# A change to a kernel

A Trainium2 kernel in Tile. Each change is traced through the code before it is run; then its result is given, and at the end why.

## The inputs

From the reference program:

~~~python
D_MODEL = 1024
BATCH = 1
SEQ = 512
DEPTH = 1
CHUNK = 64
N_META = 16
N_HEADS = 8
HEAD_DIM = 64
V_HEAD_DIM = 2 * HEAD_DIM
ATT_QK = N_HEADS * 2 * HEAD_DIM
ATT_V = N_HEADS * V_HEAD_DIM
CONV_CH = D_MODEL
CONV_K = 31
D_FF = 2816
FFN_CONV_K = 3
QB = 128
NEG_INF = -1e30
IN_COLS = 2 * ATT_QK + ATT_V + 2 * CONV_CH + 2 * D_MODEL
MIX_W = D_MODEL
MLSTM_HEADS = 4
MLSTM_DH = 3 * D_MODEL // 32
MLSTM_W = MLSTM_HEADS * MLSTM_DH
LRU_BLOCKS = 6
LRU_BW = D_MODEL // 16
LRU_W = LRU_BLOCKS * LRU_BW
LRU_CONV = 4
RG_C = 8.0
ATT_HEADS = 4
ATT_DH = D_MODEL // 16
ATT_W = ATT_HEADS * ATT_DH
IDX_HEADS = 4
IDX_DIM = 64
TOPK_MAX = 256
Q_BLOCK = CHUNK
D_FF_2 = 11 * D_MODEL // 4
FFN_CONV = 3
EPS = 1e-6
IN_SPLITS = (MLSTM_W, MLSTM_W, MLSTM_W, MLSTM_W, MLSTM_HEADS, MLSTM_HEADS,
             LRU_W, LRU_W,
             ATT_W, ATT_W, ATT_W, IDX_HEADS * IDX_DIM, IDX_DIM, IDX_HEADS)
D_IN = sum(IN_SPLITS)
_drawn_inputs = setup_inputs
def setup_inputs(seed=0):
    out = dict(first_inputs(seed))
    for name, value in second_inputs(seed + 1).items():
        if name != "x":
            out[name + "_2"] = value
    return out
def setup_inputs(seed=0):
    import zlib
    import numpy as np
    out = dict(_drawn_inputs(seed))
    spreads = {}
    factors = {'conv_ln_b': 3.434,
     'b_igate_2': 64.0,
     'b_fgate_2': 22.488,
     'lru_b_a_2': 59.626,
     'lru_b_x_2': 23.119,
     'ffn_conv_b_2': 6.942}
    for name, (base, spread) in spreads.items():
        noise = np.random.default_rng([zlib.crc32(name.encode()), seed]).standard_normal(out[name].shape)
        drawn = base * np.exp(spread * noise) if base else spread * noise
        out[name] = __import__('jax').numpy.asarray(drawn.astype(out[name].dtype))
    for name, factor in factors.items():
        out[name] = (out[name] * factor).astype(out[name].dtype)
    return out
~~~

## The kernel

This version passes the check below. Parts that the changes do not touch are left out, as marked.

~~~python
from contextlib import ExitStack
import concourse.bass as bass
import concourse.tile as tile
from concourse import mybir
from concourse.masks import make_identity
from concourse._compat import with_exitstack
F32 = mybir.dt.float32
F32R = mybir.dt.float32r
BF = mybir.dt.bfloat16
I32 = mybir.dt.int32
AF = mybir.ActivationFunctionType
ALU = mybir.AluOpType
AX = mybir.AxisListType
ADD, SUB, MUL, MAX, MIN = ALU.add, ALU.subtract, ALU.mult, ALU.max, ALU.min
P = 128
D = 1024
KD = D // P
SEQ = 512
NMETA = 16
NT = SEQ + NMETA
Q0 = NMETA - 2
NQ = NT - Q0
FF = 2816
KF = FF // P
CK = 31
# ... lines 26 to 39 left out
TABLES = {AF.Exp: 0, AF.Tanh: 0, AF.Silu: 1, AF.Gelu_apprx_tanh: 2, AF.Sqrt: 3}
# ... lines 41 to 91 left out
class Lane:
    def __init__(self, b, eng, act):
        self.b, self.eng, self.act, self.t, self.table = b, eng, act, 0.0, None
    def cost(self, name, outs, ins, func):
# ... lines 96 to 98 left out
        if self.act:
            c = (0.05 if ps else 0.093) + n * 0.833e-3 + 0.093 * (cols + len(outs) - 1)
            tb = TABLES.get(func)
# ... lines 102 to 125 left out
class Build:
# ... lines 127 to 135 left out
        self.wp = pool("wp", 3)
# ... lines 137 to 142 left out
        self.V, self.S = Lane(self, tc.nc.vector, False), Lane(self, tc.nc.scalar, True)
        self.units1 = units1()
        self.tasks, self.bg, self.feed = [], [], None
# ... lines 146 to 151 left out
    def due(self, *aps):
        return max(self.model.ready(self.model.blocks(a)) for a in aps) - self.pe - self.SLACK
# ... lines 154 to 182 left out
    def nm(self, s):
        self.n += 1
        return f"{s}_{self.n}"
    def slot(self, dt=F32):
        return self.act.tile([P, 2, NT], dt, name=self.nm("act"), tag="act")
    def flat(self, n, dt=F32):
        return self.slot(dt).rearrange("p a n -> p (a n)")[:, :n]
    def psum(self, width, bufs, at_width=1024):
# ... lines 191 to 193 left out
        pool = self.tc.tile_pool(name=f"ps{width}", bufs=2, space=bass.MemoryType.PSUM, reuse_waits="tile")
# ... lines 195 to 197 left out
        return self.reuse("mm", 2, self.ps.tile([P, self.width], F32, name=self.nm("mm"), tag="mm"))
# ... lines 199 to 213 left out
        t = self.ps.tile([P, self.at_width], F32, name=self.nm("at"), tag=f"at{i}", bufs=1)
# ... lines 215 to 228 left out
    def sm(self, cols, tag, dt=F32, bufs=None):
        return self.small.tile([P, cols], dt, name=self.nm(tag), tag=tag, bufs=bufs)
# ... lines 231 to 235 left out
    def mm(self, out, lhsT, rhs, start=True, stop=True):
        n = free(rhs)
        if rhs.dtype == F32:
            c = max(0.213, n * 4 / 2400)
        elif rhs.dtype == F32R:
            c = max(0.107, n / 2400 + 0.003)
        else:
            c = max(0.03, n / 2400)
        self.pe_op(c, out, [lhsT, rhs])
        self.nc.tensor.matmul(out, lhsT, rhs, start=start, stop=stop)
# ... lines 246 to 265 left out
    def load_params(self):
# ... lines 267 to 275 left out
        for name, r in self.PARAMS:
            ap = io[name]
            flat = ap.rearrange("a b -> (a b)") if len(ap.shape) == 2 else (
# ... lines 279 to 289 left out
        i, pt = yield from self.at_get()
# ... lines 291 to 294 left out
    def col(self, name, j, n=1):
        o = self.off[name] + j
        return self.par[:, o : o + n]
# ... lines 298 to 301 left out
        V = self.V
# ... lines 303 to 310 left out
        V = self.V
# ... lines 312 to 316 left out
        V.tensor_tensor(a, y, y, op=MUL)
        V.scalar_tensor_tensor(a, a, -0.5, v, op0=MUL, op1=MUL)
        V.scalar_tensor_tensor(y, a, 1.5, y, op0=ADD, op1=MUL)
# ... lines 320 to 324 left out
        V = self.V
        d, z, z2, s = self.sm(n, "l1d"), self.sm(n, "l1z"), self.sm(n, "l1q"), self.sm(n, "l1s")
        V.tensor_scalar(d, y, 2.0, None, op0=ADD)
        V.reciprocal(d, d)
        V.tensor_tensor(z, y, d, op=MUL)
        V.tensor_tensor(z2, z, z, op=MUL)
# ... lines 331 to 334 left out
        V.tensor_tensor(s, s, z2, op=MUL)
        V.scalar_tensor_tensor(out, s, 2.0, z, op0=ADD, op1=MUL)
# ... lines 337 to 342 left out
        i, pt = yield from self.at_get(first)
# ... lines 344 to 349 left out
        i, pt = yield from self.at_get(first)
# ... lines 351 to 373 left out
        self.S.activation(h, src, AF.Copy, scale=wcol)
# ... lines 375 to 378 left out
        for kind, j in self.units1:
# ... lines 380 to 382 left out
        for nme in ("w_conv_out", "w_out"):
# ... lines 384 to 418 left out
        raw = self.reuse("raw", 3, self.wp.tile([P, 1024], F32, name=self.nm("raw"), tag="raw"))
# ... lines 420 to 487 left out
    def load_x(self):
        nc, io, V, S = self.nc, self.io, self.V, self.S
# ... lines 490 to 493 left out
        xt = [self.flat(D) for _ in range(5)]
        xs = [self.flat(D) for _ in range(5)]
        v = self.sm(5, "xv")
        V.memset(v, 1.0)
        at = (1, 2, 3, 4, 0)
        w8 = self.flat(P)
# ... lines 500 to 520 left out
        def scale(ts, r, g):
            c = slice(512 * g, 512 * g + 512)
# ... lines 523 to 531 left out
        def square(t):
            S.activation(xs[t][: rows[t]], xt[t][: rows[t]], AF.Square, accum_out=v[: rows[t], at[t] : at[t] + 1])
        def prepare():
            S.activation(self.sm(1, "yw"), v[:, 0:1], AF.Sqrt)
# ... lines 536 to 539 left out
            for t in range(4):
# ... lines 541 to 544 left out
                if t == 0:
                    r = yield from inverse(0, 2)
                    for g in range(2):
                        scale((4, 0), r, g)
            r = yield from inverse(2, 3)
            scale((1, 2, 3), r, 0)
# ... lines 551 to 554 left out
            for j in range(2):
                S.activation(self.res[j][:, 0:512], rawv(j), AF.Copy)
            yield self.due(xs[3][:, 0:512])
            yield 4.0
            scale((1, 2, 3), r, 1)
            for j in range(2, 4):
                S.activation(self.res[j][:, 0:512], rawv(j), AF.Copy)
        def parts(p):
            for j in range(p, KD, 2):
# ... lines 564 to 567 left out
                n = self.slot(F32R)
# ... lines 569 to 574 left out
        def raw():
# ... lines 576 to 579 left out
            for j in range(4):
                S.activation(self.res[j][:, 512:], pr[:, j * NMETA : (j + 1) * NMETA], AF.Copy)
            self.at_put(i)
            for j in range(4, KD):
# ... lines 584 to 587 left out
                S.activation(self.res[j], pr[:, :NT], AF.Copy)
# ... lines 589 to 594 left out
        pt = self.mm_ps()
# ... lines 596 to 598 left out
    def lam_col(self):
        nc, io, V = self.nc, self.io, self.V
        t = self.flat(256)[0:1].rearrange("p (a n) -> p a n", n=64)
        for i, nme in enumerate(("lambda_q1", "lambda_k1", "lambda_q2", "lambda_k2")):
            nc.sync.dma_start(t[:, i, :], io[nme])
        pr = self.flat(128)[0:1].rearrange("p (a n) -> p a n", n=64)
        s = self.const.tile([1, 2], F32, name="lams")
        d = self.const.tile([1, 1], F32, name="lamd")
        self.nlam = self.const.tile([P, 1], F32, name="nlam")
        def go():
            V.tensor_tensor(pr[:, 0], t[:, 0], t[:, 1], op=MUL)
            V.tensor_tensor(pr[:, 1], t[:, 2], t[:, 3], op=MUL)
            V.tensor_reduce(s, pr, axis=AX.X, op=ADD)
            yield self.due(s)
            self.S.activation(s, s, AF.Exp)
            yield self.due(s)
            V.tensor_tensor(d, s[:, 1:2], s[:, 0:1], op=SUB)
            V.tensor_scalar(d, d, -(0.8 - 0.6), None, op0=ADD)
            yield self.due(d)
            i, pt = yield from self.at_get()
            self.mm(pt[:, 0:1], self.ones[0:1, :], d)
# ... lines 620 to 636 stand in the diff
            ops.append(lambda: V.tensor_tensor(csum, csum, a, op=ADD))
        return ops
    def attention(self, tp, h, qk, vs, ctx):
# ... lines 640 to 655 stand in the diff
                for m in range(2):
                    mm(pt[:, 512 * m : 512 * m + L], q(m), k(m, 0, L))
                if i == 0:
                    for m in range(2):
                        mm(pt[0:2, 512 * m + 256 : 512 * m + 272], qT[64 * m : 64 * m + 64, 0:2], k(m, 0, 16))
                yield self.due(pt)
                V.memset(pair(pt)[0:64, :, L - 64 : L], NEG)
                if i == 0:
# ... lines 664 to 671 stand in the diff
                self.at_put(i_at)
            else:
                for m in range(2):
                    i_at, pt = yield from self.at_get()
                    mm(pt[:, 248:512], q(m), k(m, 0, 264), True, True)
# ... lines 677 to 684 stand in the diff
            return e, l
        def first():
            for i in range(4):
                while i >= used[0] + 2:
                    yield 0.2
                made.append((yield from softmax(i)))
# ... lines 691 to 697 stand in the diff
            yield self.due(pt)
            S.activation(vt[:, :512], pt[:, :512], AF.Copy)
# ... lines 700 to 712 stand in the diff
                yield self.due(a)
                i_at, pt = yield from self.at_get()
                for t in range(i + 1):
# ... lines 716 to 722 stand in the diff
            def values(i, i_at, pt, aT):
                o = pt[:, 640:768]
# ... lines 725 to 731 stand in the diff
                S.activation(o_sb[:, 1, i * P : (i + 1) * P], ob, AF.Square, accum_out=ss0[:, i : i + 1])
                self.at_put(i_at)
            V.tensor_copy(v16[:, h, :], vt[0:16, 0:P])
            V.tensor_copy(th16[:, h, :], sg[:, 0:2])
            for i in range(4):
                while len(made) <= i:
                    yield 0.1
                e, l = made[i]
                yield self.due(e, l)
                weigh(i, e, l)
                tpos = yield from turn(i, e[:, 0, :])
# ... lines 743 to 757 stand in the diff
                tr(pt[:, i * P : (i + 1) * P], o_sb[:, 1, i * P : (i + 1) * P])
            yield self.due(pt)
            S.activation(o_sb[:, 0, :512], pt[:, :512], AF.Copy, scale=w8)
            self.at_put(i_at)
            yield self.due(o_sb)
            V.scalar_tensor_tensor(ya[:, 2:NQ], sg[:, 2:NQ], 1.0, o_sb[:, 0, :512], op0=ADD, op1=MUL)
        return first(), second()
    def first_queries(self, ctx, xa, yav):
        nc, V, S, mm, tr = self.nc, self.V, self.S, self.mm, self.tr
        sx, v16, th16, w8, _ = ctx
        c = self.const
        mx = c.tile([2, 16], F32, name="xmx")
        s3 = sx.rearrange("p h m k -> p (h m) k")
# ... lines 771 to 777 stand in the diff
        V.tensor_reduce(xl2, s3, axis=AX.X, op=ADD)
        V.reciprocal(xl, xl)
        V.tensor_scalar(xl[:, :, 1], xl[:, :, 1], self.nlam[0:2], None, op0=MUL)
        V.tensor_tensor(s3, s3, xl2[:, :, None].to_broadcast([2, 16, 16]), op=MUL)
        V.tensor_tensor(xa, sx[:, :, 0, :], sx[:, :, 1, :], op=ADD)
        yield self.due(xa)
        i_at, pt = yield from self.at_get()
# ... lines 785 to 792 left out
        for h in range(8):
            mm(po[0:2, h * P : (h + 1) * P], xaT[:, 2 * h : 2 * h + 2], v16[:, h, :])
        yield self.due(po)
        xo, xq = self.flat(D)[0:2], self.flat(D)[0:2]
        S.activation(xo, po[0:2, :], AF.Copy)
# ... lines 798 to 800 left out
        xv = self.sm(8, "xov")
        hv = lambda a: a.rearrange("p (h e) -> p h e", e=P)
        V.tensor_reduce(xv[0:2], hv(xq), axis=AX.X, op=ADD)
        V.tensor_scalar(xv[0:2], xv[0:2], 1.0 / P, 1e-6, op0=MUL, op1=ADD)
        r = self.rsqrt(xv[0:2], 8, p=2)
        V.tensor_tensor(hv(xq), hv(xo), r[0:2, :, None].to_broadcast([2, 8, P]), op=MUL)
        yield self.due(xq)
        i_at, pt = yield from self.at_get()
# ... lines 809 to 811 left out
        xy, xg = self.sm(16, "xy"), self.sm(16, "xg")
        S.activation(xy, pt[:, 0:16], AF.Copy, scale=w8)
# ... lines 814 to 832 left out
    def layer_norm(self, cvv, csum, us):
        V, S, mm = self.V, self.S, self.mm
        V.tensor_scalar(csum, csum, 1.0 / D, None, op0=MUL)
        yield self.due(csum)
        i_at, pt = yield from self.at_get(True)
        for a, b in ((0, 512), (512, NQ)):
            mm(pt[:, a:b], self.ones, csum[:, a:b])
        yield self.due(pt)
        acc = self.slot()
        mu = acc[:, 1, :NQ]
        S.activation(mu, pt[:, :NQ], AF.Copy)
        self.at_put(i_at)
        yield self.due(mu)
        sq = self.slot()
        add, flush = self.sq_sums(acc[:, 0, :NQ], [sq[:, 0, :NQ], sq[:, 1, :NQ]])
        for j in range(9):
            if j < 8:
                V.tensor_tensor(cvv(j), cvv(j), mu, op=SUB)
            if j:
                yield self.due(cvv(j - 1))
                add(cvv(j - 1))
# ... lines 854 to 858 left out
        rB = acc[:, 1, :NQ]
        yield from self.bcast_cols(r, W5, rB, True)
        yield self.due(rB)
        half = self.sm(16, "lnh")
        V.tensor_scalar(half[:, 0:8], self.col("conv_ln_w", 0, 8), 0.5, None, op0=MUL)
        V.tensor_scalar(half[:, 8:16], self.col("conv_ln_b", 0, 8), 0.5, None, op0=MUL)
        def finish(p):
            th = (sq[:, 0, :NQ], sq[:, 1, :NQ], acc[:, 0, :NQ])[p]
            for j in range(p, 8, 3):
                x, t = cvv(j), self.slot(F32R)
# ... lines 869 to 875 left out
                S.activation(t[:, 0, :NQ], x, AF.Copy)
                yield self.due(t)
                V.tensor_tensor(t[:, 1, :NQ], x, t[:, 0, :NQ].bitcast(F32), op=SUB)
# ... lines 879 to 881 left out
    def block1_mix(self, raw):
        nc, tc, io, V, S = self.nc, self.tc, self.io, self.V, self.S
        with ExitStack() as es:
            tp = es.enter_context(tc.tile_pool(name="b1", bufs=2, reuse_waits="tile"))
            cv, ya = [None] * 4, [None] * 4
            cvv = lambda j: cv[j // 2][:, j % 2, :NQ]
            yav = lambda j: ya[j // 2][:, j % 2, :NQ]
            w8 = self.const.tile([P, 1], F32, name="w8")
            cs_v = self.slot()
            csum = cs_v[:, 0, :NQ]
            sx = cs_v[0:2, 1, 0:256].rearrange("p (h m k) -> p h m k", h=8, m=2)
            xa = cs_v[0:2, 1, 256:384].rearrange("p (h k) -> p h k", h=8)
# ... lines 894 to 899 stand in the diff
                V.tensor_scalar(halfw, halfw, 0.5, None, op0=MUL)
                V.tensor_scalar(w8, self.col("subln_w", 0), 0.5 * (1.0 - (0.8 - 0.6)), None, op0=MUL)
                state["params"] = True
                yield 8.0
                yield from self.turn_params(4, self.nset)
            def runner(part):
                for h in range(8):
                    while len(atts) <= h:
                        yield 0.3
                    yield from atts[h][part]
                if part:
                    state["att"] = True
            self.start(raw(), 4.0)
            self.start(params(), 14.0)
            self.start(self.lam_col()(), 12.0)
            self.start(runner(0))
            self.start(runner(1))
            hold = {}
            def glu(s):
                def e_b(p):
# ... lines 920 to 926 stand in the diff
                    V.scalar_tensor_tensor(u[:, CK - 1 :], hold["tb"][:, 0, :NT], 1.0, p, op0=ADD, op1=MUL)
# ... lines 928 to 934 stand in the diff
                        for u in range(2):
                            kk = k - 2 * u
                            if 0 <= kk < 8:
                                if kk == 0:
                                    ws.append(self.w_take())
                                self.until(lambda: self.xn[kk] is not None)
# ... lines 941 to 946 left out
                    self.one(SEG_ALL, self.xn, e_b)
                    self.one(SEG_ALL, self.xn, e_a)
                if s == 7:
                    self.start(after_conv())
            def head(h, i):
                def e_q(p):
# ... lines 953 to 959 stand in the diff
                    hold["vs"] = self.slot()
                    S.activation(hold["vs"][:, 0, :], p, AF.Copy)
                def e_g(p):
                    S.activation(hold["vs"][:, 1, :NQ], p, AF.Tanh, scale=0.5)
                    atts.append(self.attention(tp, h, hold["qk"], hold["vs"], (sx, v16, th16, w8, yav(h), state)))
                self.one(SEG_ALL if i in (1, 2) else SEG_Q, self.xn, (e_q, e_k, e_v, e_g)[i])
            us = [None] * 8
            def after_conv():
                while self.bg:
                    yield 0.3
                yield from self.layer_norm(cvv, csum, us)
            def first():
                while "heads" not in state:
                    yield 0.3
                yield from self.first_queries((sx, v16, th16, w8, None), xa, yav)
                state["xq"] = True
            self.start(first())
            tg = [None] * 4
            tgv = lambda j: tg[j // 2][:, j % 2, :NQ]
            def gate(j):
                if j % 2 == 0:
                    tg[j // 2] = self.slot()
                self.one(SEG_Q, self.xn, lambda p: S.activation(tgv(j), p, AF.Tanh, scale=0.5))
            for kind, j in self.units1:
                if kind == "u":
                    glu(j)
                elif kind == "g":
# ... lines 987 to 990 left out
            def e_c(p, j):
                V.scalar_tensor_tensor(tgv(j), tgv(j), 1.0, p, op0=ADD, op1=MUL)
                def rest():
                    while "xq" not in state or (j == 7 and "att" not in state):
                        yield 0.3
                    V.scalar_tensor_tensor(yav(j), tgv(j), 0.5, yav(j), op0=MUL, op1=ADD)
                    t = self.slot(F32R)
                    yield self.due(yav(j))
                    self.S.activation(t[:, 0, :NQ], yav(j), AF.Copy)
                    yield self.due(t)
                    V.tensor_tensor(t[:, 1, :NQ], yav(j), t[:, 0, :NQ].bitcast(F32), op=SUB)
# ... lines 1002 to 1004 left out
            acc, sq = self.slot(), self.slot()
            add, flush = self.sq_sums(acc[:, 0, :NQ], [sq[:, 0, :NQ], sq[:, 1, :NQ]])
            self.hn = []
            def e_o(p, j):
                x = self.res[j][:, Q0:NT]
                V.tensor_tensor(x, x, p, op=ADD)
                t = self.slot(F32R)
                self.hn.append(t)
                self.split_scaled(t, x, self.col("norm_ffn_w", j), NQ)
                add(x)
            self.pairs(SEG_H, ms, e_o, have=lambda k: len(ms) > k)
            def stats():
# ... lines 1017 to 1021 left out
                rB = self.rb_tile()[:, :NQ]
# ... lines 1023 to 1036 left out
    def ffn_act(self, tg, tv, g, func):
# ... lines 1038 to 1040 left out
        self.V.tensor_tensor(tg, tg, tv, op=MUL)
        yield self.due(tg)
        self.S.activation(g[:, 0, :SEQ], tg, AF.Copy)
        yield self.due(g)
        self.V.tensor_tensor(g[:, 1, :SEQ], tg, g[:, 0, :SEQ].bitcast(F32), op=SUB)
    def block1_ffn(self):
        nc, tc, io, V, S = self.nc, self.tc, self.io, self.V, self.S
        with tc.tile_pool(name="f1", bufs=2, reuse_waits="tile") as tp:
            gs, ready = [], []
            def conv(x, t, f):
                w = lambda k: self.col("ffn_dw_w", k * 44 + f)
                yield self.due(x)
                S.activation(t, x[:, 2:NQ], AF.Identity, scale=w(2), bias=self.col("ffn_dw_b", f))
# ... lines 1054 to 1056 left out
            for p in range(KF):
                out = []
                def evac(pt, i, p=p, out=out):
                    self.until(lambda: self.rB is not None)
                    x = tp.tile([P, NQ], F32, name=self.nm("fx"), tag=f"fx{i}")
                    V.tensor_tensor(x, pt[:, 256 : 256 + NQ], self.rB, op=MUL)
                    t = tp.tile([P, SEQ], F32, name=self.nm("ft"), tag=f"ft{i}")
# ... lines 1064 to 1066 left out
                    else:
                        g = self.slot(F32R)
# ... lines 1069 to 1084 left out
            V.tensor_tensor(wfp, self.col("norm_final_w", 0, 8), self.col("norm_mix_pre_2", 0, 8), op=MUL)
            wf2 = self.const.tile([P, 8], F32, name="wf2")
            V.tensor_tensor(wf2, self.col("norm_final_w", 0, 8), self.col("norm_final_w", 0, 8), op=MUL)
            self.until(lambda: len(ready) == KF or len(self.tasks) <= 1)
            ss, sqt = self.slot(), self.slot()
# ... lines 1090 to 1092 left out
            def sums():
                if late:
                    j, sq = late.pop()
# ... lines 1096 to 1122 left out
        self.RB = None
        def stats():
# ... lines 1125 to 1135 left out
            RB = self.rb_tile()[:, :SEQ]
# ... lines 1137 to 1174 left out
        V = self.V
# ... lines 1176 to 1182 left out
        V.tensor_tensor(out, out, y, op=ADD)
    def consts2(self, c):
        nc = self.nc
        io, V = self.io, nc.vector
# ... lines 1187 to 1189 left out
        V.tensor_scalar(self.tri, self.maskS, 0.0, None, op0=ALU.is_ge)
# ... lines 1191 to 1194 left out
        for i, nme in enumerate(("b_igate_2", "b_fgate_2")):
# ... lines 1196 to 1210 left out
        for n, nme in enumerate(("lru_w_a_2", "lru_w_x_2")):
# ... lines 1212 to 1222 left out
    def block2_mix(self):
        nc, tc, io, V, S, mm, tr = self.nc, self.tc, self.io, self.V, self.S, self.mm, self.tr
        R = self.R
        halves = lambda t: (t[:, 0, :SEQ], t[:, 1, :SEQ])
        tt = lambda o, a, b, op: V.tensor_tensor(o, a, b, op=op)
        stt = lambda o, a, s, b, op0, op1: V.scalar_tensor_tensor(o, a, s, b, op0=op0, op1=op1)
        v44 = lambda a: a.rearrange("p (t h) -> p t h", h=4)
        pair = lambda pt: pt.rearrange("p (a n) -> p a n", a=2)
        with ExitStack() as es:
            tp = es.enter_context(tc.tile_pool(name="b2", bufs=3, reuse_waits="tile"))
            cst = es.enter_context(tc.tile_pool(name="b2c", bufs=1, reuse_waits="tile"))
            g16 = lambda n: cst.tile([P, 16], F32, name=n)
            B = {}
# ... lines 1236 to 1289 left out
            def scores():
                for t in (1, 2, 3):
                    L = P * (t + 1)
                    sc = scs[t] = tp.tile([P, SEQ], F32, name=self.nm("sc"), tag="sc")
# ... lines 1294 to 1325 left out
            def lrus():
                yield from wait("sp")
                st = []
                for i in range(3):
# ... lines 1330 to 1345 left out
                    for q, (a, pt) in enumerate(ats):
                        yield self.due(pt)
                        S.activation((tr_, ti)[q], pt, AF.Tanh, scale=0.5, bias=self.hb[:, 3 * q + i : 3 * q + i + 1])
                        self.at_put(a)
                    S.activation(d, tr_, AF.Exp, scale=spm[:, i : i + 1], bias=spm[:, i : i + 1])
                    S.activation(tr_, tr_, AF.Tanh, scale=sp2[:, i : i + 1], bias=sp2[:, i : i + 1])
                    yield self.due(ti)
                    stt(ti, ti, 1.0, xc, ADD, MUL)
                    yield self.due(d)
                    stt(ti, d, 1.0, ti, ADD, MUL)
                for _, tr_, _, _ in st:
                    S.activation(tr_, tr_, AF.Sqrt, scale=0.25)
                for i, (xc, tr_, ti, d) in enumerate(st):
                    yield self.due(tr_)
                    tt(ti, ti, tr_, MUL)
# ... lines 1361 to 1364 left out
                gl = B["lg"]
                for g in gl:
                    S.activation(g, g, AF.Gelu_apprx_tanh)
                for i, (xc, _, _, _) in enumerate(st):
                    g = gl[i]
                    yield self.due(g, xc)
                    tt(xc, xc, g, MUL)
                    yield self.due(xc)
                    x = self.slot(F32R)
                    S.activation(x[:, 0, :SEQ], xc, AF.Copy)
                    yield self.due(x)
                    tt(x[:, 1, :SEQ], xc, x[:, 0, :SEQ].bitcast(F32), SUB)
# ... lines 1377 to 1379 left out
            def memory(h):
                i, pt = yield from self.at_get()
                mm(pt[:, 0:512], self.ident[0:4, h : h + 1].to_broadcast([4, P]), self.M)
                yield self.due(pt)
                MB, MBm = halves(self.slot())
                S.activation(MB, pt[:, 0:512], AF.Copy)
                tt(MBm.rearrange("p (t n) -> p t n", n=P), pt[:, 0:512].rearrange("p (t n) -> p t n", n=P),
                   self.maskS[:, None, :].to_broadcast([P, 4, P]), ADD)
                self.at_put(i)
                ks = [(c, d) for hh, c, d in km if hh == h]
                wa = self.flat(1024)
                wb = MB[:, 0:256]
                wv = {0: wa[:, 0:512], 1: wa[:, 512:896], 2: wb, 3: wa[:, 896:1024]}
                def prod(s, o):
                    for n, (c, d) in enumerate(ks):
                        mm(o, d[:, s * P : s * P + P], B["mq"][c][:, s * P : SEQ], n == 0, n == len(ks) - 1)
                    ac = aa[:, 4 * s + h : 4 * s + h + 1]
                    S.activation(wv[s][:, 0:P], MBm[:, s * P : s * P + P], AF.Exp, scale=-1.0, bias=ac)
                    if s < 3:
                        S.activation(wv[s][:, P:], MB[:, s * P + P : SEQ], AF.Exp, scale=-1.0, bias=ac)
                yield self.due(MBm)
                late = None
                for group in ((0,), (1, 3), (2,), ()):
# ... lines 1403 to 1411 left out
                    if late:
                        li, lpt, lplaces = late
                        yield self.due(lpt, *[wv[s] for s in lplaces])
                        for s in lplaces:
                            tt(wv[s], wv[s], lplaces[s], MUL)
# ... lines 1417 to 1422 left out
                for t in range(4):
                    for s in range(t + 1):
                        mm(po[:, t, :], wv[s][:, (t - s) * P : (t - s) * P + P], B["va"][s // 2][:, s % 2, h, :],
# ... lines 1426 to 1428 left out
                for q in range(2):
                    S.activation(nums[q][:, :, h, :], po[:, 2 * q : 2 * q + 2, :], AF.Copy)
                self.at_put(i)
            def memories():
                yield from wait("gates")
                yield from wait("va")
                for _ in range(2):
                    nums.append(self.flat(776).rearrange("p (t h e) -> p t h e", t=2, e=97))
                heads = list(range(4))
                def stream():
                    while heads:
                        h = heads.pop(0)
# ... lines 1441 to 1447 left out
                for q in range(2):
                    dn = nums[q][:, :, :, 96]
                    v2 = lambda a: a[:, 8 * q : 8 * q + 8].rearrange("p (t h) -> p t h", h=4)
                    stt(v2(den), dn, -1.0, dn, MUL, MAX)
                    sq = self.flat(768).rearrange("p (t h e) -> p t h e", t=2, e=96)
                    S.activation(sq, nums[q][:, :, :, 0:96], AF.Square)
                    yield self.due(sq)
                    V.tensor_reduce(v2(ss), sq, axis=AX.X, op=ADD)
                tt(den, den, em, MAX)
                V.reciprocal(rd, den)
                tt(ss, ss, rd, MUL)
                tt(ss, ss, rd, MUL)
                V.tensor_scalar(ss, ss, 1.0 / 96, 1e-6, op0=MUL, op1=ADD)
                r = self.rsqrt(ss, 16)
                tt(rd, rd, r, MUL)
                yield from wait("mo")
                ha = []
                for q in range(2):
                    o = self.flat(768).rearrange("p (t h e) -> p t h e", t=2, e=96)
                    scl = rd[:, 8 * q : 8 * q + 8].rearrange("p (t h o) -> p t h o", h=4, o=1)
                    tt(o, nums[q][:, :, :, 0:96], scl.to_broadcast([P, 2, 4, 96]), MUL)
                    of = o.rearrange("p t h e -> p t (h e)")
                    for c0, c1, mo in ((0, 128, B["mo"][0]), (128, 384, B["mo"][1])):
                        stt(of[:, :, c0:c1], mo[:, 2 * q : 2 * q + 2], 1.0, of[:, :, c0:c1], ADD, MUL)
# ... lines 1472 to 1474 left out
                for c in range(3):
# ... lines 1476 to 1478 left out
                    yield self.due(pt)
                    x = self.slot(F32R)
                    S.activation(x[:, 0, :SEQ], pt[:, :SEQ], AF.Copy, scale=self.wn[:, c : c + 1])
                    yield self.due(x)
                    stt(x[:, 1, :SEQ], pt[:, :SEQ], self.wn[:, c : c + 1], x[:, 0, :SEQ].bitcast(F32), MUL, SUB)
# ... lines 1484 to 1490 stand in the diff
                yield from wait(f"aq{hp}")
                yield from wait(f"ak{hp}")
                if t:
                    yield from wait(f"mask{t}")
                L = P * (t + 1)
                yield self.due(B["aq"][hp], B["ak"][hp], self.mbs)
                i, pt = yield from self.at_get()
                o = pt[:, :L]
                mm(o, B["aq"][hp][r64, t * P : t * P + P], B["ak"][hp][r64, :L], True, t == 0)
                if t:
                    mm(o, self.identb, self.mbs[:, 512 * (t - 1) : 512 * (t - 1) + L], False, True)
# ... lines 1502 to 1520 stand in the diff
                yield self.due(eT)
# ... lines 1522 to 1533 stand in the diff
                    yield from sparse(n)
                    flags.add(f"sp{n}")
            def sparse_out():
                for c in range(2):
                    for n in range(16):
                        if STEPS[n][1] // 2 == c:
                            yield from wait(f"sp{n}")
                    yield self.due(osb[0])
                    i, pt = yield from self.at_get()
                    for t in range(4):
                        tr(pt[:, t * P : t * P + P], osb[0][:, t, c * P : c * P + P])
                    x = self.slot(F32R)
                    h = x[:, 0, :SEQ]
                    yield self.due(pt)
                    S.activation(h, pt[:, :SEQ], AF.Copy)
                    yield self.due(x)
                    tt(x[:, 1, :SEQ], pt[:, :SEQ], h.bitcast(F32), SUB)
                    self.at_put(i)
                    hc[6 + c] = x
            R2 = lambda q, shp: R[:, 2 * q : 2 * q + 2].rearrange("p (t o) -> p t o", o=1).to_broadcast(shp)
            def done(name, o):
                self.until(lambda: self.RB is not None)
                RB = self.RB
                kind, n = name[:2], name[2:]
                if name == "idx":
                    B["ik"], B["gT"] = halves(self.slot())
                    tt(B["gT"][64:76], o[64:76], RB[64:76], MUL)
                    tt(B["ik"][0:64], o[0:64], RB[0:64], MUL)
                    tt(B["ik"][64:128], o[0:64], RB[0:64], MUL)
                    self.start(gates(), 4.0)
                elif kind in ("iq", "mq", "aq", "ak", "lg"):
                    n = int(n)
                    if n % 2 == 0:
                        B[name] = halves(self.slot())
# ... lines 1568 to 1574 stand in the diff
                    n = int(n)
                    lx[n] = tp.tile([P, 3 + SEQ], F32, name=self.nm("lx"), tag="lx", bufs=5)
                    nc.gpsimd.memset(lx[n][:, 0:3], 0.0)
                    tt(lx[n][:, 3:], o, RB, MUL)
                elif kind == "mk":
                    for ci, (h, c) in enumerate(self.combos):
                        if c == int(n):
                            if len(km) % 2 == 0:
                                B["ks"] = halves(self.slot())
                            d = B["ks"][len(km) % 2]
                            stt(d, o, self.kmask[:, ci : ci + 1], RB, MUL, MUL)
# ... lines 1586 to 1590 left out
            def done_tok(name, t, p0):
                q, u = t // 2, t % 2
                cp = lambda o, i: S.activation(o, i, AF.Copy, scale=R[:, t : t + 1])
                if name == "av":
                    if t == 0:
                        B["av"] = self.flat(1024).rearrange("p (t e) -> p t e", e=256)
                    cp(B["av"][:, t], p0)
                elif name == "t0":
                    if t == 0:
                        B["va"] = [self.flat(776).rearrange("p (t h e) -> p t h e", t=2, e=97) for _ in range(2)]
                        for x in B["va"]:
                            nc.gpsimd.memset(x[:, :, :, 96:97], 1.0)
                    va = B["va"]
                    cp(va[q][:, u, 0:2, 0:96], p0[:, 0:192].rearrange("p (h e) -> p h e", e=96))
                    cp(va[q][:, u, 2, 0:64], p0[:, 192:256])
                elif name == "t1":
                    if t == 0:
                        B["mo"] = [B["lg2"][1].rearrange("p (t e) -> p t e", t=4)]
                    va = B["va"]
                    cp(va[q][:, u, 2, 64:96], p0[:, 0:32])
                    cp(va[q][:, u, 3, 0:96], p0[:, 32:128])
                    cp(B["mo"][0][:, t], p0[:, 128:256])
                else:
                    if t == 0:
                        B["mo"].append(self.flat(1024).rearrange("p (t e) -> p t e", t=4))
                    cp(B["mo"][1][:, t], p0)
                if t == 3:
                    if name == "t2":
                        for x in B["mo"]:
                            S.activation(x, x, AF.Tanh, scale=0.5)
# ... lines 1621 to 1629 left out
            while n < len(U):
# ... lines 1631 to 1641 left out
                elif U[n][1] == "tok":
                    pts = [self.mm_ps(), self.mm_ps()]
                    ws = [self.w_take(), self.w_take()]
                    for t in range(4):
                        o = pts[t % 2][:, t // 2 * 256 : t // 2 * 256 + 256]
                        for k in range(8):
# ... lines 1648 to 1650 left out
                            mm(o, xs(0), wh[:, k % 4, :], k == 0, False)
                            mm(o, xs(0), wl[:, k % 4, :], False, False)
                            mm(o, xs(1), wh[:, k % 4, :], False, k == 7)
# ... lines 1654 to 1661 left out
            acc, sq = self.slot(), self.slot()
            adds, flushes = [], []
            for h in range(2):
                cols = slice(HALF * h, HALF * h + HALF)
# ... lines 1666 to 1669 left out
            def e_m(p, j, half):
                if half == 0 and j % 2 == 0:
                    mix.extend(halves(self.slot()))
                cols = slice(HALF * half, HALF * half + HALF)
                S.activation(mix[j][:, cols], p, AF.Copy, scale=self.col("norm_mix_post_2", j))
# ... lines 1675 to 1690 left out
    def post_norm(self, half, acc, sq, mix, flush):
        V, S = self.V, self.S
        cols = slice(HALF * half, HALF * half + HALF)
        s1, rB, sqs = acc[:, 0, cols], acc[:, 1, cols], [sq[:, q, cols] for q in range(2)]
        def scale(out):
# ... lines 1696 to 1700 left out
        if half == 0:
            S.activation(self.sm(1, "yw"), self.ones[:, 0:1], AF.Sqrt)
        yield self.due(*sqs)
        flush()
        yield from scale(rB)
        self.normed = half
        add, flush = self.sq_sums(s1, sqs)
        def rest(j, x, t):
            w = self.col("norm_ffn_pre_2", j)
# ... lines 1710 to 1717 left out
        todo = []
# ... lines 1719 to 1737 left out
    def block2_ffn(self, out):
        nc, tc, io, V, S, mm, tr = self.nc, self.tc, self.io, self.V, self.S, self.mm, self.tr
        with tc.tile_pool(name="f2", bufs=2, reuse_waits="tile") as tp:
# ... lines 1741 to 1888 left out
    raw = b.load_x()
# ... lines 1890 to 1921 left out
~~~

## The check

Each version is built for the chip and then run in the instruction-level simulator with its race detector on. The run must end, and the outputs must be finite and agree with the reference within bounds. A version can fail by a data race, a semaphore race, a deadlock, NaN or inf, wrong values, a read of memory that it has not written, or a refusal by the build. The simulator fills memory that was never written with NaN and refuses most reads of bytes that still belong to an earlier tile. Tile gives a tile its slot at its first write; tiles of one tag take their slots in the order in which the code first writes them, while other ready work may be reordered; a deadlock over slots is found when the kernel is built.

## Change 1, to the kernel above

~~~diff
--- before.py
+++ after.py
@@ -620,17 +620,13 @@
             V.tensor_copy(self.nlam, pt[:, 0:1])
             self.at_put(i)
         return go
-    def conv_ops(self, j, u, a, b, csum):
+    def conv_ops(self, j, u, a, csum):
         V = self.V
         w = lambda k: self.col("conv_dw_w", k * 8 + j)
-        ops = [
-            lambda: V.tensor_scalar(a, u[:, 0:NQ], w(0), self.col("conv_dw_b", j), op0=MUL, op1=ADD),
-            lambda: V.tensor_scalar(b, u[:, 1 : 1 + NQ], w(1), None, op0=MUL),
-        ]
-        for k in range(2, CK):
-            d = a if k % 2 == 0 else b
-            ops.append(lambda k=k, d=d: V.scalar_tensor_tensor(d, u[:, k : k + NQ], w(k), d, op0=MUL, op1=ADD))
-        ops.append(lambda: V.tensor_tensor(a, a, b, op=ADD))
+        self.S.activation(a, u[:, 0:NQ], AF.Identity, scale=w(0), bias=self.col("conv_dw_b", j))
+        ops = []
+        for k in range(1, CK):
+            ops.append(lambda k=k: V.scalar_tensor_tensor(a, u[:, k : k + NQ], w(k), a, op0=MUL, op1=ADD))
         if j == 0:
             ops.append(lambda: V.tensor_copy(csum, a))
         else:
@@ -640,16 +636,16 @@
         V, S, mm, tr = self.V, self.S, self.mm, self.tr
         sx, v16, th16, w8, ya, state = ctx
         qT, kT, vT, sg = qk[:, 0, :], qk[:, 1, :], vs[:, 0, :], vs[:, 1, :]
-        made, used = [], [0]
+        made, used, l0 = [], [0], self.sm(4, "l0", bufs=4)
         k = lambda m, a, b: kT[64 * m : 64 * m + 64, a:b]
         pair = lambda pt: pt.rearrange("p (a n) -> p a n", a=2)
         def softmax(i):
             L = 144 + 128 * i
             q = lambda m: qT[64 * m : 64 * m + 64, 2 + 128 * i : 130 + 128 * i]
-            mx, nb, l = self.sm(2, "mx"), self.sm(2, "nb"), self.sm(2, "ll")
+            nb, l = self.sm(2, "nb"), self.sm(1, "ll")
             e = self.slot()
             def ex(m, sv):
-                S.activation(e[:, m, :L], sv, AF.Exp, bias=nb[:, m : m + 1], scale=0.125, accum_out=l[:, m : m + 1])
+                S.activation(e[:, m, :L], sv, AF.Exp, bias=nb[:, m : m + 1], accum_out=l if m else l0[:, i : i + 1])
             yield self.due(qT)
             if i < 3:
                 i_at, pt = yield from self.at_get()
@@ -664,8 +660,7 @@
                     V.tensor_copy(sx[:, h, :, :], pair(pt)[0:2, :, 256:272])
                     if h == 7:
                         state["heads"] = True
-                V.tensor_reduce(mx, pair(pt)[:, :, :L], axis=AX.X, op=MAX)
-                V.tensor_scalar(nb, mx, -0.125, None, op0=MUL)
+                V.tensor_reduce(nb, pair(pt)[:, :, :L], axis=AX.X, op=MAX, negate=True)
                 yield self.due(nb)
                 for m in range(2):
                     ex(m, pt[:, 512 * m : 512 * m + L])
@@ -677,8 +672,7 @@
                     mm(pt[:, 512:776], q(m), k(m, 264, 528), True, True)
                     yield self.due(pt)
                     V.memset(pt[0:64, 712:776], NEG)
-                    V.tensor_reduce(mx[:, m : m + 1], pt[:, 248:776], axis=AX.X, op=MAX)
-                    V.tensor_scalar(nb[:, m : m + 1], mx[:, m : m + 1], -0.125, None, op0=MUL)
+                    V.tensor_reduce(nb[:, m : m + 1], pt[:, 248:776], axis=AX.X, op=MAX, negate=True)
                     yield self.due(nb)
                     ex(m, pt[:, 248:776])
                     self.at_put(i_at)
@@ -691,7 +685,7 @@
         def second():
             yield self.due(vT)
             i_at, pt = yield from self.at_get()
-            vt = tp.tile([P, 640], F32, name=self.nm("vt"), tag="vt")
+            vt = state["vt"][h % 2]
             for t in range(4):
                 tr(pt[:, t * P : (t + 1) * P], vT[:, t * P : (t + 1) * P])
             tr(pt[0:16, 512:640], vT[:, 512:528])
@@ -700,13 +694,12 @@
             S.activation(vt[0:16, 512:640], pt[0:16, 512:640], AF.Copy)
             self.at_put(i_at)
             o_sb = self.slot()
-            rl0, ss0 = self.sm(4, "rl0"), self.sm(4, "ss0")
+            ss0 = self.sm(4, "ss0")
             def weigh(i, e, l):
                 L = 144 + 128 * i
-                rl, kap = self.sm(2, "rl"), self.sm(1, "kap")
+                rl, kap = self.sm(1, "rl"), self.sm(1, "kap")
                 V.reciprocal(rl, l)
-                V.scalar_tensor_tensor(kap, l[:, 0:1], rl[:, 1:2], self.nlam, op0=MUL, op1=MUL)
-                V.tensor_copy(rl0[:, i : i + 1], rl[:, 0:1])
+                V.scalar_tensor_tensor(kap, l0[:, i : i + 1], rl, self.nlam, op0=MUL, op1=MUL)
                 V.scalar_tensor_tensor(e[:, 0, :L], e[:, 1, :L], kap, e[:, 0, :L], op0=MUL, op1=ADD)
             def turn(i, a):
                 L = 144 + 128 * i
@@ -716,7 +709,7 @@
                     tr(pt[:, t * P : (t + 1) * P], a[:, t * P : (t + 1) * P])
                 tr(pt[0:16, 512:640], a[:, L - 16 : L])
                 yield self.due(pt)
-                aT = tp.tile([P, 640], F32, name=self.nm("aT"), tag="aT")
+                aT = state["aT"][i % 2]
                 S.activation(aT[:, : (i + 1) * P], pt[:, : (i + 1) * P], AF.Copy)
                 S.activation(aT[0:16, 512:640], pt[0:16, 512:640], AF.Copy)
                 return i_at, pt, aT
@@ -725,7 +718,7 @@
                 yield self.due(aT)
                 for t in range(i + 1):
                     mm(o, aT[:, t * P : (t + 1) * P], vt[:, t * P : (t + 1) * P], t == 0, False)
-                mm(o, aT[0:16, 512:640], vt[0:16, (i + 1) * P : (i + 2) * P], False, True)
+                mm(o, aT[:, 512:640], vt[:, (i + 1) * P : (i + 2) * P], False, True)
                 yield self.due(pt)
                 ob = o_sb[:, 0, i * P : (i + 1) * P]
                 S.activation(ob, o, AF.Copy)
@@ -743,15 +736,18 @@
                 yield from values(i, *tpos)
                 used[0] = i + 1
             yield self.due(ss0)
-            v = self.sm(4, "ssv")
+            v, rl0 = self.sm(4, "ssv"), self.sm(4, "rl0")
+            V.reciprocal(rl0, l0)
             V.tensor_tensor(v, rl0, rl0, op=MUL)
             V.tensor_tensor(v, v, ss0, op=MUL)
             V.tensor_scalar(v, v, 1.0 / P, 1e-6, op0=MUL, op1=ADD)
             r = self.rsqrt(v, 4)
             sc = self.sm(4, "sc")
             V.tensor_tensor(sc, r, rl0, op=MUL)
-            o3 = lambda q: o_sb[:, q, :512].rearrange("p (t e) -> p t e", e=P)
-            V.tensor_tensor(o3(1), o3(0), sc[:, :, None].to_broadcast([P, 4, P]), op=MUL)
+            yield self.due(sc)
+            for i in range(4):
+                b = slice(i * P, (i + 1) * P)
+                S.activation(o_sb[:, 1, b], o_sb[:, 0, b], AF.Copy, scale=sc[:, i : i + 1])
             yield self.due(o_sb)
             i_at, pt = yield from self.at_get()
             for i in range(4):
@@ -771,7 +767,7 @@
         V.tensor_reduce(mx, s3, axis=AX.X, op=MAX)
         V.tensor_tensor(s3, s3, mx[:, :, None].to_broadcast([2, 16, 16]), op=SUB)
         yield self.due(s3)
-        S.activation(s3, s3, AF.Exp, scale=0.125)
+        S.activation(s3, s3, AF.Exp)
         yield self.due(s3)
         xl = c.tile([2, 8, 2], F32, name="xl")
         xl2 = xl.rearrange("p h m -> p (h m)")
@@ -894,6 +890,10 @@
             th16 = self.const.tile([P, 8, 2], F32, name="th16")
             v16 = self.flat(8 * P)[0:16].rearrange("p (h e) -> p h e", e=P)
             atts, state = [], {}
+            for nme in ("vt", "aT"):
+                state[nme] = [tp.tile([P, 640], F32, name=f"{nme}{q}", tag=f"{nme}{q}", bufs=1) for q in range(2)]
+                for x in state[nme]:
+                    nc.gpsimd.memset(x[:, 512:640], 0.0)
             def params():
                 yield from self.turn_params(0, 4)
                 halfw = self.col("conv_dw_w", 0, 8 * CK)
@@ -920,7 +920,7 @@
                     hold["tb"] = self.slot()
                     S.activation(hold["tb"][:, 0, :NT], p, AF.Tanh, scale=0.5)
                 def e_a(p):
-                    while len(self.bg) > CK + 2:
+                    while len(self.bg) > CK:
                         self.bg.pop(0)()
                     u = tp.tile([P, CK - 1 + NT], F32, name=self.nm("u"), tag="u")
                     nc.gpsimd.memset(u[:, : CK - 1], 0.0)
@@ -928,7 +928,7 @@
                     if s % 2 == 0:
                         cv[s // 2] = self.slot()
                     self.until(lambda: "params" in state)
-                    self.bg.extend(self.conv_ops(s, u[:, Q0:], cvv(s), hold["tb"][:, 1, :NQ], csum))
+                    self.bg.extend(self.conv_ops(s, u[:, Q0:], cvv(s), csum))
                 if s == 0:
                     pts, ws = [self.mm_ps(), self.mm_ps()], []
                     for k in range(10):
@@ -953,7 +953,7 @@
                     if h % 2 == 0:
                         ya[h // 2] = self.slot()
                     hold["qk"] = self.slot()
-                    S.activation(hold["qk"][:, 0, :NQ], p, AF.Copy)
+                    S.activation(hold["qk"][:, 0, :NQ], p, AF.Copy, scale=0.125)
                 def e_k(p):
                     S.activation(hold["qk"][:, 1, :], p, AF.Copy)
                 def e_v(p):
@@ -1484,7 +1484,7 @@
                     self.at_put(i)
                     hc[c] = x
             STEPS = [(t, h) for t in range(4) for h in range(4)]
-            osb, todo = [], list(range(16))
+            osb, todo, ets = [], list(range(16)), []
             def sparse(n):
                 t, hd = STEPS[n]
                 hp, r64 = hd // 2, slice(64 * (hd % 2), 64 * (hd % 2) + 64)
@@ -1502,19 +1502,20 @@
                 yield self.due(pt)
                 if t == 0:
                     V.memset(o[0:64, L - 64 :], NEG)
-                mx, nb, l, rl = (self.sm(1, x, bufs=5) for x in ("smx", "snb", "sll", "srl"))
-                V.tensor_reduce(mx, o, axis=AX.X, op=MAX)
-                V.tensor_scalar(nb, mx, -0.125, None, op0=MUL)
+                nb, l, rl = (self.sm(1, x, bufs=5) for x in ("snb", "sll", "srl"))
+                V.tensor_reduce(nb, o, axis=AX.X, op=MAX, negate=True)
                 yield self.due(nb)
                 e = tp.tile([P, 3 + SEQ], F32, name=self.nm("e"), tag="lx", bufs=5)
-                S.activation(e[:, :L], o, AF.Exp, bias=nb, scale=0.125, accum_out=l)
+                S.activation(e[:, :L], o, AF.Exp, bias=nb, accum_out=l)
                 self.at_put(i)
                 yield self.due(l, e[:, :L])
                 i, pt = yield from self.at_get()
                 for k in range(t + 1):
                     tr(pt[:, k * P : k * P + P], e[:, k * P : k * P + P])
                 yield self.due(pt)
-                eT = self.flat(SEQ)
+                while not ets:
+                    yield 0.1
+                eT = ets.pop()
                 S.activation(eT[:, :L], pt[:, :L], AF.Copy)
                 self.at_put(i)
                 V.reciprocal(rl, l)
@@ -1522,12 +1523,14 @@
                 i, pt = yield from self.at_get()
                 for k in range(t + 1):
                     mm(pt[:, 0:64], eT[:, k * P : k * P + P], B["av"][:, k, 64 * hd : 64 * hd + 64], k == 0, k == t)
+                ets.append(eT)
                 yield self.due(pt)
                 V.tensor_scalar(osb[0][:, t, 64 * hd : 64 * hd + 64], pt[:, 0:64], rl, None, op0=MUL)
                 self.at_put(i)
             def sparses():
                 yield from wait("av")
                 if not osb:
+                    ets.extend(halves(self.slot()))
                     osb.append(self.flat(1024).rearrange("p (t e) -> p t e", e=256))
                 while todo:
                     n = todo.pop(0)
@@ -1568,7 +1571,10 @@
                         if n == 0:
                             B[kind] = []
                     B[kind].append(B[f"{kind}{n - n % 2}"][n % 2])
-                    tt(B[kind][-1], o, RB, MUL)
+                    if kind == "aq":
+                        stt(B[kind][-1], o, 0.125, RB, MUL, MUL)
+                    else:
+                        tt(B[kind][-1], o, RB, MUL)
                     if name == "iq1":
                         self.start(scores_when(), 0.8)
                 elif kind == "lx":
~~~

### Trace

1. Hunks in diff order.
- `conv_ops`: argument `b` goes. Tap 0 becomes an immediate `self.S.activation(a, ..., AF.Identity, ...)`; taps 1 to 30 all go on `a`.
- `attention`/`softmax`: new tag `l0` ([P,4], `bufs=4`), `l` narrows to one column, `mx` goes, `negate=True` appears, and the Exp scale goes.
- `second`: `vt` and `aT` come from `state`; `rl0` is formed late; the last value matmul takes 128 rows; normalisation moves to four ScalarE copies.
- `first_queries`: the Exp scale goes.
- `block1_mix`: tags `vt0`, `vt1`, `aT0`, `aT1` with a memset of columns 512:640; the `bg` threshold becomes `CK`; `e_q` scales by 0.125.
- `sparse`: `smx` goes, `negate=True` appears, and `eT` comes from a two-entry list `ets` on one `act` slot.
- `done`: `aq` is scaled by 0.125.

2. Convolution count. The old list had 2 + 29 + 1 + 1 = 33 = CK + 2 entries. The new one has 30 taps plus one `csum` entry = 31 = CK. `while len(self.bg) > CK` therefore still leaves at most the preceding channel's entries. Channel s=2 writes a new `u` in the slot of s=0, and every s=0 entry has already been popped. The two-slot `u` tag holds.

3. Convolution values. Tap k=1 reads `u[:, 1 : 1 + NQ]`, k=15 reads from 15, and k=30 reads from 30. With `u[:, Q0:]` the width is 30 + 528 - 14 = 544, and 30 + NQ = 30 + 514 = 544, so the last tap ends exactly at the end. Tap 0 supplies `w(0)*u + bias`. Is `w(0)` already halved when the activation is issued? `self.until(lambda: "params" in state)` stands before the call, and `state["params"] = True` follows the halving. The immediate issue closes there. `scale` and `bias` are [P,1] columns, which ACTIVATE takes.

4. Is `a` ordered between engines? ScalarE writes it, and VectorE then reads and rewrites it in place 30 times. These are plain tile accesses, so Tile places the semaphores, including same-engine read-after-write waits. The Trainium skill's Vector engine page warns that the drain alone does not make that safe. Both SBUF inputs start at partition 0, so the quadrant hazard does not arise.

5. Slots for the convolution. `cv[s // 2]` is first written earlier, while `hold["tb"]` now ends at the `u` write instead of at the last odd tap. At the point of `cv`'s first write, nothing on `tb` remains to be issued later. Pressure on the `act` tag falls here.

6. Softmax scaling. `e_q` writes 0.125*q over all NQ columns, so every product from `qT`, including the two early queries copied into `sx`, carries the factor. `nb` is the negated maximum, and Exp computes `exp(s - max)`. In `first_queries` the maximum is subtracted first and the Exp has no scale, so that agrees. Masked entries at NEG still give zero. For i=3, each `m` writes its own column of `nb` before its `ex`.

7. Does `l0` survive long enough? `ex(0)` writes `l0[:, i]`, and `ex(1)` writes `l`. `first()` for the next head can make only two steps (`while i >= used[0] + 2`) until that head's `second()` advances. `runner(1)` takes the heads in order. At most two heads' `l0` are live against four slots. `V.reciprocal(rl0, l0)` comes after i=3, when columns 0 to 3 are all written. `kap` = l0/l1 * nlam, as formerly. Space: the growth is four small columns, with `mx` and `smx` removed from these functions; it is small.

8. `accum_out=l if m else l0[...]` and `V.reciprocal(rl, l)` have matching [P,1] shapes. `rl` as a pointer scalar is fp32 [P,1] in SBUF. This is legal.

9. Full-height last matmul: who writes rows 16 to 127 of `aT[:, 512:640]`? The new `nc.gpsimd.memset(x[:, 512:640], 0.0)` does, and it targets SBUF. Rows 0 to 15 are rewritten on each use, and no printed line touches the others. For i=0, `vt[:, 128:256]` is fully written by the `pt[:, :512]` copy, and zeros annul its rows 16 up. i=2 reads `vt[:, 384:512]`, also written. i=3 reads `vt[:, 512:640]`: rows 0:16 come from the copy and the rest from the memset. No NaN enters the product 0 * x by an unwritten byte.

10. Reuse of those tiles. `aT` alternates 0,1,0,1 over i, and `vt` over h. A rewrite by ScalarE against older PE reads is a dependency on the same tile, so Tile orders it. Four tags of one buffer occupy the same 4 * 2560 bytes as two tags of two. Each tag creates one tile only, so no slot wait can arise.

11. Normalisation. ScalarE reads `o_sb[:, 0, b]` with `scale=sc[:, i : i + 1]` and overwrites the squares in half 1. The squares matter only through `ss0`, which was accumulated before. `due(sc)` follows the VectorE write, and Tile orders the access in any case. The later transposes read half 1 after it.

12. `aq`: `stt(B[kind][-1], o, 0.125, RB, MUL, MUL)` gives (o*0.125)*RB. `RB` multiplied the same projection before. The PSUM page allows one PSUM tensor input; `o` is the projection output, and the `rb_tile()` line that would place `RB` is left out. The added mask in `mbs` is no longer divided by 8, so its negative entries only become stronger. `tensor_reduce(nb, o, negate=True)` matches the scale-free Exp. The Lane wrapper's keyword handling is left out, so `negate` is not decided by a printed line.

13. `ets`: does a popped half ever go unreturned or get used twice? Pop occurs before the ScalarE copy, and append follows the issue of the last matmul. The next writer is issued after those reads and overlaps the same bytes, so Tile adds the WAR wait. Matmul k reads columns k*128 up to (k+1)*128, all of them within the `[:, :L]` that the copy writes. For t=0 that is 128 columns, for t=3 it is 512.

14. Can the builder spin in `while not ets: yield 0.1`? That wait holds an at-tile `i`, while a holder of `eT` still needs `at_get` before it appends. With two concurrent `sparses` the list is never empty at a pop. With three, one waiter holds one at-tile and another at-tile must circulate. Among the sparse streams alone, a cycle needs both `eT` holders out of at-tiles while waiters own all of them: four streams with two at-tiles, or five with three. The number of started streams and of at-tiles in block 2 is left out. No printed line establishes that cycle.

15. Slot pressure in block 2: one `act` slot now lives from the first to the last sparse step, where each step formerly took a fresh slot for `eT`. While steps wait on `mask{t}`, one more slot is held; while several run, fewer are. The slot count is left out, so a shortage cannot be formed.

16. Weighing. Values, written bytes, tap bounds and tile lifetimes all close. The riskiest new access is the 128-row read of `aT[:, 512:640]` and `vt[:, 512:640]`, closed by the memset of those columns on all four tiles. The remaining doubt is a build-time stall at `while not ets` or over the persistent slot, which the printed code does not show. The forecast is a pass, with a hang as the main alternative.

Verdict before the run: it passes the check (chance of passing: 72 in 100).

### Result

The version passed the check. It also gave the right result on a Trainium2 chip.

## Why change 1 passed

A near version deadlocked:

~~~text
DeadlockException: Deadlock detected!
Tile u_430_3427 (needed by I-3428, InstMemset from kernel.py::926) is waiting for a slot of tag 'u' of pool 'b1' (bufs=2); all of that tag's slots are held by u_311_2529, u_368_2970.
Tile raw_438_3503 (needed by I-3504, InstDMACopy from kernel.py::422) is waiting for a slot of tag 'raw' of pool 'wp' (bufs=3); all of that tag's slots are held by raw_406_3237, raw_419_3335, raw_432_3438.
Tile mm_437_3496 (needed by I-3497, InstMatmult from kernel.py::245) is waiting for a slot of tag 'mm' of pool 'ps1024' (bufs=2); all of that tag's slots are held by mm_418_3328, mm_431_3431.
[cut]
~~~

From that version to this one:

~~~diff
--- before.py
+++ after.py
@@ -921,5 +921,5 @@
                     S.activation(hold["tb"][:, 0, :NT], p, AF.Tanh, scale=0.5)
                 def e_a(p):
-                    while len(self.bg) > CK + 2:
+                    while len(self.bg) > CK:
                         self.bg.pop(0)()
                     u = tp.tile([P, CK - 1 + NT], F32, name=self.nm("u"), tag="u")
~~~

The change makes a channel's list shorter: 30 taps plus one `csum` entry, 31 = `CK`, where the old code made 33. Tag `u` has two slots, so channel s takes the slot of channel s-2. `while len(self.bg) > CK` pops from the front until at most 31 entries remain, which are those of channel s-1; the last read of the older `u` is therefore issued before the new `u` is first written.

The near version kept `CK + 2`. That can leave 33 entries: 31 of channel s-1 and the last two of s-2, namely tap k=30, which reads the old `u`, and the `csum` entry. The `InstMemset` for `u_430_3427` is then issued ahead of that tap. The message agrees: it waits while `u_311_2529` and `u_368_2970` hold both slots. The waits on `raw` and `mm` likely follow from it; the message is cut and does not name the held-back tap.

The rule comes from the code and the message: while `u` has two slots, no tap of channel s-2 may still be queued when the new `u` is first written, and a pop threshold of one channel's entry count ensures that. The kernel before the change kept it, since 33 = `CK + 2`. The near version is stopped in the build, so nothing of it reaches a chip; this version was right on one.

The trace in hindsight. Step 2 decided it: it counted 31 entries against `CK` and tied the threshold to the two `u` slots, the very line the near version lacks. Step 16 ranked the 128-row read as riskiest instead, though step 2 had already closed the place that broke.

Two statements are false. One is in step 7: "the growth is four small columns". `l0` is [P,4] with `bufs=4`, so that tag alone is 16 fp32 columns, 64 bytes per partition before padding; still small. The other is in step 5, "instead of at the last odd tap": the old code last read that half of `hold["tb"]` in `V.tensor_tensor(a, a, b, op=ADD)`, after all the taps; its life is shortened all the same.

Steps 12, 14 and 15 rested on left-out lines (`negate` in the Lane wrapper, the number of sparse streams and at-tiles, the `act` slot count). The build and run settle that none of these fails here; other stream counts were not run.

To carry over. When a change alters how many deferred operations a stage queues, recount the list against the pop threshold and check that the last queued reader of a rotating tile is issued before that slot's next first write.
